# A change to a kernel

A Trainium2 kernel in raw Bass. Each change is traced through the code before it is run; then its result is given, and at the end why.

## The inputs

From the reference program:

~~~python
D_MODEL = 1024
BATCH = 1
SEQ = 256
DEPTH = 2
GRID_W = 64
CTX_LEN = 256
HEAD_DIM = 64
ATT_WIDTH = D_MODEL // 2
ML_WIDTH = D_MODEL // 4
POOL_WIDTH = D_MODEL - ATT_WIDTH - ML_WIDTH
MIX_WIDTH = ATT_WIDTH + ML_WIDTH + POOL_WIDTH
ATT_HEADS = ATT_WIDTH // HEAD_DIM
ATT_KV_HEADS = ATT_HEADS // 4
KV_WIDTH = ATT_KV_HEADS * HEAD_DIM
ML_HEADS = ML_WIDTH // HEAD_DIM
POOL_WINDOWS = (2, 4, 8, 16)
POOL_GROUPS = len(POOL_WINDOWS)
POOL_GROUP_DIM = POOL_WIDTH // POOL_GROUPS
N_GATES = 4 * ML_HEADS
IN_SPLITS = (ATT_WIDTH, KV_WIDTH, KV_WIDTH, ML_WIDTH, ML_WIDTH, ML_WIDTH, ML_WIDTH, N_GATES, POOL_WIDTH)
IN_WIDTH = sum(IN_SPLITS)
IN_OFFSETS = tuple(int(o) for o in np.cumsum(IN_SPLITS)[:-1])
D_FF = -(-8 * D_MODEL // (3 * 256)) * 256
Q_BLOCK = 128
CHUNK = 128
ROPE_THETA = 10000.0
EPS = 1e-6
F32 = jnp.float32
DEPTH_2 = 1
NORM_EPS = 1e-6
D_FF_2 = 2816
ATTN_HEAD_DIM = 64
ATTN_HEADS_PER_GROUP = 4
ATTN_GROUPS = ((128, 1), (512, 4), (2048, 16))
def setup_inputs(seed=0):
    out = dict(first_inputs(seed))
    for name, value in second_inputs(seed + 1).items():
        if name != "x":
            out[name + "_2"] = value
    return out
def setup_inputs(seed=0):
    import zlib
    import numpy as np
    out = dict(_drawn_inputs(seed))
    spreads = {}
    factors = {'q_norm': 8.0,
     'k_norm': 8.0,
     'ml_norm': 7.679,
     'gate_bias_2': 4.885,
     'rwkv_w2_2': 8.0,
     'rwkv_a0_2': 4.299,
     'rwkv_a2_2': 4.651,
     'rwkv_k_k_2': 5.367,
     'rwkv_k_a_2': 3.812,
     'rwkv_ln_w_2': 4.188,
     'rwkv_ln_b_2': 8.0,
     'ffn2_norm_2': 3.095}
    for name, (base, spread) in spreads.items():
        noise = np.random.default_rng([zlib.crc32(name.encode()), seed]).standard_normal(out[name].shape)
        drawn = base * np.exp(spread * noise) if base else spread * noise
        out[name] = jnp.asarray(drawn.astype(out[name].dtype))
    for name, factor in factors.items():
        out[name] = (out[name] * factor).astype(out[name].dtype)
    return out
~~~

## The kernel

This version passes the check below. Parts that the changes do not touch are left out, as marked.

~~~python
from contextlib import ExitStack
import numpy as np
import concourse.bass as bass
from concourse import mybir
F32 = mybir.dt.float32
F32R = mybir.dt.float32r
ALU = mybir.AluOpType
ACT = mybir.ActivationFunctionType
AX = mybir.AxisListType.X
P = 128
D = 1024
KT = D // P
T = 256
TA = 2 * T
HD = 64
# ... lines 16 to 28 left out
UNIT = 2048
TPU = UNIT // P
RING = 3
W_SLOTS = 3
# ... lines 33 to 37 left out
def constant_table():
# ... lines 39 to 58 left out
    half = HD // 2
    f32 = np.float32
    inv = (1.0 / (f32(10000.0) ** (np.arange(0, half, 2, dtype=f32) / f32(half)))).astype(f32)
# ... lines 62 to 99 left out
    for l in range(LEVELS):
        b = 1 << l
        low = (s // (2 * b) == t // (2 * b)) & (s % (2 * b) >= b) & (t % (2 * b) < b)
        lev.append(low)
        levT.append((s // (2 * b) == t // (2 * b)) & (t % (2 * b) >= b) & (s % (2 * b) < b))
# ... lines 105 to 141 left out
for _l in range(DEPTH):
    PHASES += [(f"ada{_l}", "raw", [UNIT] * (ADA_UNITS if _l == 0 else ADA_FIRST)), (f"tma{_l}", "split", [KT // 2 * TMA] * 2),
               (f"fm{_l}", "split", [UNIT] * 4 + [UNIT // 2, UNIT]), (f"tmb{_l}", "split", [KT // 2 * TMB] * 2),
               (f"out{_l}", "split", [UNIT] * 4)] + ffn_units(_l)
PHASES += ffn_units(2) + [("qk", "split", [UNIT] * 6), ("v", "split", [KT // 2 * 384] * 4), ("rkv", "split", [UNIT] * 7 + [UNIT // 2] + [UNIT] * 6),
# ... lines 147 to 155 left out
def fill_pieces(l):
# ... lines 157 to 164 left out
    for tt, (lo, hi) in ((0, a), (1, a), (0, b), (1, b), (2, a), (3, a), (2, b), (3, b)):
        out.append(("tmb", lo * 2 // KT, tt, lo, hi, 0, lo > 0))
    return out
FILL = [fill_pieces(l) for l in range(DEPTH)]
# ... lines 169 to 174 left out
def fill_last_step(l, phase, i):
    return max([step_of(l, x) for x, p in enumerate(FILL[l]) if p[:2] == (phase, i)], default=-1)
# ... lines 177 to 179 left out
UNITS, FIRST_OF_KIND = [], {}
_count = {"split": 0, "raw": 0}
def load_next(name, i):
    kind = KIND[name]
    if i == 0:
        FIRST_OF_KIND[name] = _count[kind]
    UNITS.append((name, i, COLUMNS[name][i], kind, _count[kind]))
# ... lines 187 to 195 left out
for _l in range(DEPTH):
    load_all(f"tma{_l}")
# ... lines 198 to 224 left out
GROUPS, FIRST_GROUP = [], {}
def groups(name, n, banks, act, dve, at=None):
    FIRST_GROUP[name] = len(GROUPS)
    for x in range(n):
        bank = (GROUPS[-1][0] + GROUPS[-1][1]) % 4 if GROUPS else 0
        bank += -bank % banks
        GROUPS.append((bank % 4 if at is None else at[x % len(at)], banks, act, dve))
# ... lines 232 to 237 left out
for _l in range(DEPTH):
    groups(f"tma{_l}", 1, 4, 1, 1)
# ... lines 240 to 248 left out
FIRST_GROUP["qk"] = FIRST_GROUP["qk_0"]
# ... lines 250 to 255 left out
ACT_EMPTIED = np.cumsum([g[2] for g in GROUPS]).tolist()
DVE_EMPTIED = np.cumsum([g[3] for g in GROUPS]).tolist()
BEFORE = [max([x for x in range(g) if GROUPS[x][0] < GROUPS[g][0] + GROUPS[g][1] and GROUPS[g][0] < GROUPS[x][0] + GROUPS[x][1]],
              default=None) for g in range(len(GROUPS))]
def fill_group(l, x):
    phase, i, m = FILL[l][x][:3]
    done = [p[:2] + ((p[2],) if p[4] - p[3] < KT else ()) for p in FILL[l] if p[-1]]
    return FIRST_GROUP[f"fill{l}"] + (done.index(("tmb", 1, m)) if phase == "tmb" else
                                      next(y for y, d in enumerate(done) if d[:2] == (phase, i) and d[2:] in ((), (m,))))
RELEASE, _own = [], 0
for _u in SPLIT_UNITS:
# ... lines 267 to 272 left out
    if _kt:
        _tiles = min((_i + 1) * TPU, KT * _kt)
        _end = FIRST_GROUP[_n] + _tiles // _kt - 1 if _tiles % _kt == 0 else None
    elif _n[:3] == "tma" or _n == "v":
        _end = FIRST_GROUP[_n] + _i // 2 if _i % 2 else None
    elif _n[:2] == "fm" and _i < FILL_FROM:
        _end = FIRST_GROUP[f"{_n}_{_i}"]
# ... lines 280 to 285 left out
    elif _n == "attn_up":
        _end = FIRST_GROUP[_n] + 3
    else:
        _end = FIRST_GROUP[_n] + _i
    if _end is None:
        _own += 1
    RELEASE.append(("unit", _own) if _end is None else ("group", _end + 1))
SLOT, HAD = [], []
_last = [None] * (W_SLOTS + 1)
for _s, _u in enumerate(SPLIT_UNITS):
    _n, _i = UNITS[_u][:2]
    _free = 2 if (_n[:2] == "fm" and _i >= FILL_FROM) or _n[:3] == "tmb" else W_SLOTS
    _slot = min(range(_free), key=lambda j: -1 if _last[j] is None else _last[j])
    if _n[:3] == "tma" or (_n[:2] == "fm" and _i < FILL_FROM):
        _slot = {"tma": (0, 1), "fm": (2, 0)}[_n[:-1]][_i]
    if _n in ("attn_up", "rwkv_out"):
        _slot = W_SLOTS if _n == "attn_up" else _i % W_SLOTS
    SLOT.append(_slot)
    HAD.append(_last[_slot])
# ... lines 305 to 309 left out
SUMS_DONE = [sum(x is not None for x in SUMS[:r + 1]) for r in range(len(SUMS))]
# ... lines 311 to 317 left out
def build(nc, dram, out):
    ctx = ExitStack()
    with ctx:
# ... lines 321 to 346 left out
        H_MIX = GATE2 + KT * T
# ... lines 348 to 367 left out
        h_mix = over("h_mix", H_MIX, [KT, 2, T])
# ... lines 369 to 373 left out
        ps = ctx.enter_context(nc.psum_tensor("ps", [P, 8, 512], F32))
# ... lines 375 to 393 left out
        par_in, const_in, first_in, x_in, second_in, lora2_in = (sem(f"{x}_in") for x in ("par", "const", "first", "x", "second", "lora2"))
# ... lines 395 to 397 left out
        group_done, act_emptied, dve_emptied = sem("group_done"), sem("act_emptied"), sem("dve_emptied")
# ... lines 399 to 450 left out
        def act_split(act, upto):
            while split_upto["act"] < min(upto, len(SPLIT_UNITS)):
                s = split_upto["act"]
                u = SPLIT_UNITS[s]
                cols = UNITS[u][2]
                act.wait_ge(loaded[u % RING], 16 * (u // RING + 1))
                if HAD[s] is not None:
                    kind, count = RELEASE[HAD[s]]
                    act.wait_ge(group_done if kind == "group" else unit_done, count)
                act.activation(slots[SLOT[s]][:, 0, 0:cols], ring[:, u % RING, 0:cols], ACT.Copy).then_inc(w_high, 1)
                split_upto["act"] += 1
        def dve_split(dve, upto):
            while split_upto["dve"] < min(upto, len(SPLIT_UNITS)):
                s = split_upto["dve"]
                u = SPLIT_UNITS[s]
                cols = UNITS[u][2]
                dve.wait_ge(w_high, s + 1)
                dve.tensor_tensor(slots[SLOT[s]][:, 1, 0:cols], ring[:, u % RING, 0:cols], slots[SLOT[s]][:, 0, 0:cols],
                                  ALU.subtract).then_inc(w_low, 1)
                split_upto["dve"] += 1
        def pe_weights(pe, s):
            pe.wait_ge(w_low, s + 1)
        def pe_group(pe, g):
            if (b := BEFORE[g]) is not None:
                if ACT_EMPTIED[b]:
                    pe.wait_ge(act_emptied, ACT_EMPTIED[b])
                if DVE_EMPTIED[b]:
                    pe.wait_ge(dve_emptied, DVE_EMPTIED[b])
            return GROUPS[g][0]
        def weight_tile(pe, o, s, at, cols, high, low, first, final):
            pe.matmul(o, slots[SLOT[s]][:, 0, at:at + cols], high, start=first, stop=False)
            pe.matmul(o, slots[SLOT[s]][:, 0, at:at + cols], low, start=False, stop=False)
            return pe.matmul(o, slots[SLOT[s]][:, 1, at:at + cols], high, start=False, stop=final)
        def token_tile(pe, o, s, at, cols, high, low, first, final):
            pe.matmul(o, high, slots[SLOT[s]][:, 0, at:at + cols], start=first, stop=False)
            pe.matmul(o, high, slots[SLOT[s]][:, 1, at:at + cols], start=False, stop=False)
            return pe.matmul(o, low, slots[SLOT[s]][:, 0, at:at + cols], start=False, stop=final)
        def pe_residual(pe, phase, h, c0, n, kt, norm=None, order=None, first=0, late=None):
            s0, g0 = FIRST_OF_KIND[phase], FIRST_GROUP[phase]
            order = order or list(range(kt))
            for m in range(KT):
                bank = GROUPS[g0 + m][0] if first and m < 2 else pe_group(pe, g0 + m)
                for x, k in enumerate(order):
                    if first and m < 2 and x < kt - first:
                        continue
                    if late is not None and (m, k) == (0, late[0]):
                        pe.wait_ge(*late[1:])
                    t = m * kt + x
                    if t % TPU == 0:
                        pe_weights(pe, s0 + t // TPU)
                    mm = weight_tile(pe, ps[:, bank, 0:n], s0 + t // TPU, t % TPU * P, P, h[:, k, 0, c0:c0 + n],
                                     h[:, k, 1, c0:c0 + n], x == 0, x == kt - 1)
                    if x == kt - 1:
                        mm.then_inc(group_done, 1)
                    elif t % TPU == TPU - 1:
                        mm.then_inc(unit_done, 1)
            if norm is not None and norm not in LATE:
                pe_square_sums(pe, norm)
        def dve_residual(dve, phase, c0, n, gates, norm=None):
# ... lines 510 to 516 stand in the diff
                    x = xT[:, m, c0 + lo:c0 + hi]
                    if phase[:5] in ("down2", "down3"):
                        y = stage_buf[:, m % 2, 0:T]
                        link(dve.scalar_tensor_tensor(out=y, in0=ps[:, bank, lo:hi], scalar=s, in1=rstd[:, 0:T], op0=ALU.mult, op1=ALU.mult))
                        ins = dve.tensor_tensor(x, x, y, ALU.add)
                        continue
                    ins = dve.scalar_tensor_tensor(out=x, in0=ps[:, bank, lo:hi], scalar=s, in1=x, op0=ALU.mult, op1=ALU.add)
                ins.then_inc(dve_emptied, 1)
                if norm in LATE and m >= 1:
# ... lines 526 to 536 stand in the diff
                    act.wait_ge(dve_emptied, DVE_EMPTIED[g0 + m])
# ... lines 538 to 543 stand in the diff
        def act_square(act, r, m):
            c0, n = NORMS[r]
            if r and m == 0:
                act.wait_ge(norm_sum, SUMS_DONE[r - 1])
            elif m >= 3 and r == 0:
                act.wait_ge(first_add, m - 2)
            elif m >= 3:
                act.wait_ge(norm_add, ADDS * (SUMS[r] - 1) + m - 2)
            at = square_at(r, m)
            ins = act.activation(square[:, at, 0:n], xT[:, m, c0:c0 + n], ACT.Square, scale=1.0 / 32)
            if r == 4:
                ins = act.activation(square[:, at, T:TA], xT[:, m, T:TA], ACT.Square, scale=late_root[:, m:m + 1])
# ... lines 556 to 595 left out
        def dve_norm(dve, r, dst, scale, low=None, before=None):
# ... lines 597 to 599 left out
            if before is not None:
                before()
            per = n // T
            def low_part(m):
                h, shift = low
                for x, (lo, hi) in enumerate(norm_pieces(r)):
                    dve.wait_ge(h_high, H_DONE[r] + m * per + x + 1)
                    src, high, o = dst(m, lo, hi), h[:, m, 0, lo:hi], h[:, m, 1, lo:hi]
                    if shift is None:
                        ins = dve.tensor_tensor(o, src, high, ALU.subtract)
                    else:
                        ins = dve.scalar_tensor_tensor(out=o, in0=src, scalar=shift(m, x), in1=high, op0=ALU.add, op1=ALU.subtract)
                    ins.then_inc(h_low, 1)
            first = FIRST_OF_KIND[f"tma{r // 2}"] if r in (0, 2) else None
            for m in range(KT + 1):
# ... lines 615 to 618 left out
                if first is not None and m == 0:
                    dve_split(dve, first + 1)
                    low_part(0)
                elif m >= 1 and low is not None and (first is None or m > 1):
                    low_part(m - 1)
                if first is not None and m == 2:
                    dve_split(dve, first + 2)
        def act_high(act, r, src, h, shift):
            for m in range(KT):
                for x, (lo, hi) in enumerate(norm_pieces(r)):
                    act.wait_ge(norm_x, NORM_X[r] + m * (NORMS[r][1] // T) + x + 1)
                    if shift is None:
                        ins = act.activation(h[:, m, 0, lo:hi], src(m, lo, hi), ACT.Copy)
                    else:
                        ins = act.activation(h[:, m, 0, lo:hi], src(m, lo, hi), ACT.Identity, bias=shift(m, x))
                    ins.then_inc(h_high, 1)
        def gain_of(norm, m):
            return late_gain[:, m:m + 1] if norm == 4 else C("ffn2_norm", m)
        def dve_late_gains(dve):
            dve.tensor_tensor(late_gain[:, :], C("final_norm", 0, KT), C("ffn1_norm", 0, KT), ALU.mult)
            link(dve.tensor_scalar(late_root[:, :], C("final_norm", 0, KT), 1.0 / 32, None, ALU.mult))
        def dve_late_low(dve, norm, m):
            dve.wait_ge(h_high, H_DONE[LATE[norm]] + m + 1)
            dve.scalar_tensor_tensor(out=h_lat[:, m, 1, :], in0=xT[:, m, T:TA], scalar=gain_of(norm, m), in1=h_lat[:, m, 0, :],
                                     op0=ALU.mult, op1=ALU.subtract).then_inc(h_low, 1)
        late_v, late_rt, up_scaled = sem("late_v"), sem("late_rt"), sem("up_scaled")
        def act_late_root(act, norm):
            if norm == 4:
                act.wait_ge(norm_sum, SUMS_DONE[4])
                act.activation(rstd[:, T:TA], ps[:, 5, 0:T], ACT.Sqrt, bias=eps_col[:, 0:1])
# ... lines 649 to 651 left out
            else:
                act_root(act, norm)
        def dve_late_root(dve, norm):
            dve.wait_ge(norm_rt, SUMS[norm] + 1)
            if norm == 4:
# ... lines 657 to 663 left out
        def pe_h_tile(pe, r, k):
            pe.wait_ge(h_low, H_DONE[r] + (k + 1) * (NORMS[r][1] // T))
# ... lines 666 to 674 left out
        def h2_tile(m, lo, hi):
            return h2[:, m, lo:hi]
        def ffn_operands(r):
            return (hidden_both, h_both, TA, 0) if r == 0 else (hidden_lat, h_lat, T, T)
        AHEAD = W_SLOTS - 1
        h_gated = sem("h_gated")
        def hidden_done(r, x, f):
            return sum(FT for y in range(r)) + sum(FFN_PARTS[r][:x]) + f
        def pe_ffn(pe, r, norm, next_norm):
            hidden, h, n, c0 = ffn_operands(r)
            for x, f in enumerate(FFN_PARTS[r]):
# ... lines 686 to 697 stand in the diff
                            pe_square_sums(pe, {2: 4, 3: 7}[r])
                    mm.then_inc(group_done, 1)
                    if r == 0:
                        tile = hidden_done(0, x, i)
                        if 1 <= tile <= ADA_UNITS - ADA_FIRST:
                            pe.wait_ge(ada_rows, ADA_UNITS + max(ada_at_tile(tile - 1).stop, 0))
                            pe_ada_sums(pe, tile - 1)
                        for a in ada_at_tile(tile):
                            pe_ada_unit(pe, ADA_UNITS + a)
                if r == 0 and x == len(FFN_PARTS[0]) - 1:
                    pe_ada_fold(pe, ADA_UNITS + ADA_FIRST - 1)
                pe.wait_ge(h_gated, hidden_done(r, x, f - 2))
                final = x == len(FFN_PARTS[r]) - 1
                pe_residual(pe, f"down{r}_{x}", hidden, 0, n, f, next_norm if final else None,
                            late=(f - 2, h_gated, hidden_done(r, x, f)))
        def up_banks(g, n):
            bank = GROUPS[g][0]
            return (ps[:, bank, 0:n], ps[:, bank + 1, 0:n]) if n == TA else (ps[:, bank, 0:n], ps[:, bank, n:2 * n])
        def act_ffn(act, r, next_norm):
            _, _, n, c0 = ffn_operands(r)
            for x, f in enumerate(FFN_PARTS[r]):
                up = f"up{r}_{x}"
                for i in range(f):
                    g = FIRST_GROUP[up] + i
                    act_split(act, FIRST_OF_KIND[up] + i + 1 + AHEAD)
                    act.wait_ge(group_done, g + 1)
# ... lines 724 to 737 left out
        def dve_ffn(dve, r, gates, next_norm):
            hidden, _, n, c0 = ffn_operands(r)
            for x, f in enumerate(FFN_PARTS[r]):
                up = f"up{r}_{x}"
                for i in range(f):
                    g = FIRST_GROUP[up] + i
                    dve_split(dve, FIRST_OF_KIND[up] + i + 1 + AHEAD)
                    t = stage_buf[:, i % 2, 0:n]
                    if x and i == 0:
                        dve.wait_ge(group_done, g + 1)
                    if r >= 2:
                        if i == 0:
                            dve_late_root(dve, {2: 4, 3: 7}[r])
                        dve.wait_ge(group_done, g + 1)
# ... lines 752 to 829 left out
        HALF = KT // 2
# ... lines 831 to 835 left out
        def pool_ada(pool):
# ... lines 837 to 840 left out
            for n in range(2 * units):
# ... lines 842 to 847 left out
                half = w.rearrange("p (k c) -> p k c", k=HALF)
                plink(pool.tensor_tensor(half, half, c, ALU.mult))
# ... lines 850 to 877 left out
        def fm_out(layer, i, m):
            _, n = unit_tokens(layer, FM_ORDER[i][1])
            bank = GROUPS[FIRST_GROUP[f"fm{layer}_{i}"]][0]
            return ps[:, bank + m, 0:n] if n == TA else ps[:, bank, m * n:(m + 1) * n]
        def pe_project(pe, layer):
            s0, g = FIRST_OF_KIND[f"tma{layer}"], FIRST_GROUP[f"tma{layer}"]
            bank = pe_group(pe, g)
            for k in range(KT):
                s = s0 + 2 * k // KT
                if k % (KT // 2) == 0:
                    pe_weights(pe, s)
                pe_h_tile(pe, 2 * layer, k)
# ... lines 890 to 895 left out
            mm.then_inc(group_done, 1)
            for i, (tile, full) in enumerate(FM_ORDER[:FILL_FROM]):
                c0, n = unit_tokens(layer, full)
                s = FIRST_OF_KIND[f"fm{layer}"] + i
                pe_group(pe, FIRST_GROUP[f"fm{layer}_{i}"])
                pe_weights(pe, s)
                for m in range(2):
                    for k in range(KT):
                        mm = weight_tile(pe, fm_out(layer, i, m), s, (m * KT + k) * P, P, h_in[:, k, 0, c0:c0 + n],
# ... lines 905 to 907 left out
                mm.then_inc(group_done, 1)
# ... lines 909 to 913 left out
            last = FIRST_GROUP[f"fill{layer}"] - 1
# ... lines 915 to 932 left out
        def evacuate_project(eng, copy, mine, split, layer, me, gate_rows):
            s0, g = FIRST_OF_KIND[f"fm{layer}"], FIRST_GROUP[f"tma{layer}"]
            split(eng, s0 + 1)
            eng.wait_ge(group_done, g + 1)
            bank = GROUPS[g][0] + 2 * me
            half = tm[:, 2 * me:2 * me + 2, :]
            copy(half[:, :, MG:AV], ps[:, bank:bank + 2, MG - 4:AV - 4])
            for tt in range(2):
                ins = copy(half[:, tt, MV:MG].rearrange("p (h c) -> p h c", h=4)[:, :, 0:HD],
                           ps[:, bank + tt, 0:4 * HD].rearrange("p (h c) -> p h c", h=4))
            ins.then_inc(mine, 1)
            split(eng, s0 + 2 + (me == 0))
            gate_rows(eng, layer)
            for i, (tile, full) in enumerate(FM_ORDER[:FILL_FROM]):
                c0, n = unit_tokens(layer, full)
                g = FIRST_GROUP[f"fm{layer}_{i}"]
                high = proj_part[:, tile, c0:c0 + n]
                if me == 0:
                    eng.wait_ge(group_done, g + 1)
                    copy(proj[:, tile + 1, c0:c0 + n], fm_out(layer, i, 1)).then_inc(mine, 1)
                    eng.activation(high, fm_out(layer, i, 0), ACT.Copy).then_inc(mq_high, 1)
                else:
                    eng.wait_ge(mq_high, 4 * layer + i + 1)
                    eng.tensor_tensor(beside(tile, c0, n), by_segment(fm_out(layer, i, 0)), by_segment(high), ALU.subtract).then_inc(mine, 1)
            if me == 0:
                split(eng, s0 + 4)
        def fill_upto(layer, step):
            return FIRST_OF_KIND[f"fm{layer}"] + FILL_FROM + sum(fill_split_step(layer, x) <= step for x in range(len(FILL_UNITS)))
        def pe_fill(pe, layer, x):
            phase, i, m, k0, k1, at, done = FILL[layer][x]
            s, g = FIRST_OF_KIND[f"{phase}{layer}"] + i, fill_group(layer, x)
            bank = GROUPS[g][0]
            if k0 == 0 and at == 0:
                pe_group(pe, g)
            pe_weights(pe, s)
            for k in range(k0, k1):
                if phase == "fm":
                    c0, n = unit_tokens(layer, FM_ORDER[i][1])
                    mm = weight_tile(pe, ps[:, bank, at:at + n], s, (m * KT + k) * P, P, h_in[:, k, 0, c0:c0 + n],
# ... lines 972 to 976 left out
            if done:
                mm.then_inc(group_done, 1)
            elif (phase, i, m) == ("tmb", 0, 3):
# ... lines 980 to 982 left out
        def act_fill_pieces(act, layer, pieces):
            for x in pieces:
                phase, i, m, k0, k1, at, done = FILL[layer][x]
                if not done:
                    continue
                g = fill_group(layer, x)
                act.wait_ge(group_done, g + 1)
                if phase == "tmb":
                    ins = act.activation(tm[:, m, AV:TM], ps[:, GROUPS[g][0], 0:TMB], ACT.Copy)
                else:
                    o = ps[:, GROUPS[g][0], 0:TA]
                    tile = FM_ORDER[i][0] + m
                    c0, n = unit_tokens(layer, FM_ORDER[i][1])
                    if at:
                        ins = act.activation(proj[:, tile - 1:tile + 1, c0:c0 + n],
                                             ps[:, GROUPS[g][0], :].rearrange("p (m t) -> p m t", m=2), ACT.Copy)
                    else:
                        ins = act.activation(proj[:, tile, c0:c0 + n], ps[:, GROUPS[g][0], 0:n], ACT.Copy)
# ... lines 1001 to 1082 left out
        at_s, at_max, at_exp, at_p, at_t, at_pt, at_o, at_high, at_out = (
            sem(f"at_{x}") for x in ("scores", "max", "exp", "probs", "turned", "probsT", "o", "high", "out"))
# ... lines 1085 to 1131 left out
        def act_attention(act, layer):
            units, base = attention_units(layer), AT_BASE[layer]
            n = len(units)
            for i in range(n + 5):
                if i == 4:
                    act_readout_high(act, layer)
                if i == 8:
                    act_split(act, FIRST_OF_KIND[f"out{layer}"] + 1)
# ... lines 1140 to 1158 left out
        def dve_attention(dve, layer):
            units, base = attention_units(layer), AT_BASE[layer]
            n = len(units)
            for i in range(n + 6):
                if i == 8:
                    dve_split(dve, FIRST_OF_KIND[f"out{layer}"] + 1)
# ... lines 1165 to 1186 left out
        pl_mean, pl_in, pl_y, pl_high, pl_low = (sem(f"pl_{x}") for x in ("mean", "in", "y", "high", "low"))
        def pool_segments(layer):
            return (0, 1) if layer < DEPTH - 1 else (1,)
        def pe_pool_means(pe, layer):
            last = FIRST_GROUP[f"out{layer}"] - 1
# ... lines 1192 to 1267 left out
        def pe_gate_rows(pe, layer):
            pe.wait_ge(act_emptied, ACT_EMPTIED[FIRST_GROUP[f"tma{layer}"]])
            pe.wait_ge(dve_emptied, DVE_EMPTIED[FIRST_GROUP[f"tma{layer}"]])
# ... lines 1271 to 1282 left out
        def pe_mlstm(pe, layer):
# ... lines 1284 to 1312 left out
            for h in range(4):
                hh = 4 * layer + h
                b = 64 * (h % 2)
                for s in range(4):
# ... lines 1317 to 1324 left out
                    high, low = (0, 1) if h < 2 else (1, 0)
                    pe.matmul(o, k[high], q[high], start=True, stop=False)
                    pe.matmul(o, k[high], q[low], start=False, stop=False)
                    pe.matmul(o, k[low], q[high], start=False, stop=True).then_inc(ml_s, 1)
# ... lines 1329 to 1362 left out
        def act_mlstm(act, layer):
# ... lines 1364 to 1378 left out
            for h in range(4):
                for s in range(4):
# ... lines 1381 to 1394 left out
                    act_split(act, fill_upto(layer, step))
# ... lines 1396 to 1415 left out
        ml_hsum, ml_sig, ml_ss, ml_rt, ml_mixed, ml_high = (sem(f"ml_{x}") for x in ("hsum", "sig", "ss", "rt", "mixed", "high"))
# ... lines 1417 to 1427 left out
        def dve_gate_rows(dve, layer):
# ... lines 1429 to 1437 left out
            dve_split(dve, FIRST_OF_KIND[f"fm{layer}"] + FILL_FROM + 1)
# ... lines 1439 to 1454 left out
        def dve_mlstm(dve, layer):
# ... lines 1456 to 1485 left out
            if layer == DEPTH - 1:
                dve_split(dve, FIRST_OF_KIND[f"fm{layer}"] + FILL_FROM + 2)
            log_weights(0)
            dve_split(dve, FIRST_OF_KIND[f"fm{layer}"] + FILL_FROM + 2)
            for n in range(16):
# ... lines 1491 to 1510 left out
                dve_split(dve, fill_upto(layer, n))
# ... lines 1512 to 1555 left out
        s_probs = [a(768) for _ in range(2)]
        s_probsT = [a(768) for _ in range(2)]
        a = Area(REST + 4 * T, FIXED)
        s_cos = [a(2 * T) for _ in range(2)]
        s_sin = [a(2 * T) for _ in range(2)]
        a = Area(REST + 24 * T, AREA)
        s_small = a(64).rearrange("p (k n) -> p k n", k=4)
        g_wc = a(2 * 8).rearrange("p (b j c) -> p b j c", b=2, j=2)
        k_a1 = a(8)
        a = Area(RPROJ, FREE2)
        ya = a(KT * T).rearrange("p (m t) -> p m t", t=T)
        a(KT * T)
# ... lines 1568 to 1592 stand in the diff
                    pe_rope(pe, i - 2)
            for c in range(2):
                bank = pe_group(pe, FIRST_GROUP["v"] + c)
                for k in range(KT):
                    s = FIRST_OF_KIND["v"] + 2 * c + 2 * k // KT
                    if k % (KT // 2) == 0:
                        pe_weights(pe, s)
                    for tt in range(2):
                        tok = slice(tt * P, (tt + 1) * P)
                        mm = token_tile(pe, ps[:, bank + tt, 0:384], s, k % (KT // 2) * 384, 384, h_mix[:, k, 0, tok],
                                        h_mix[:, k, 1, tok], k == 0, k == KT - 1)
# ... lines 1604 to 1607 left out
                mm.then_inc(group_done, 1)
                if c == 0:
                    pe_rope(pe, 5)
        def qk_emptied(eng, i):
            g = FIRST_GROUP["qk"] + i
            if GROUPS[g][2]:
# ... lines 1614 to 1635 left out
        def evacuate_qkv(eng, copy, mine, split, me, rope=None):
            for i in range(6):
                g = FIRST_GROUP["qk"] + i
                split(eng, FIRST_OF_KIND["qk"] + i + 1 + AHEAD)
                if GROUPS[g][2 + me]:
                    eng.wait_ge(group_done, g + 1)
                    copy(qkT[:, 2 * i:2 * i + 2, :], ps[:, GROUPS[g][0], :].rearrange("p (m t) -> p m t", t=T)).then_inc(mine, 1)
# ... lines 1643 to 1646 left out
            for c in range(2):
                g = FIRST_GROUP["v"] + c
                split(eng, FIRST_OF_KIND["v"] + 2 * c + 2 + AHEAD)
                if rope and c == 0:
                    rope(eng, 4)
                eng.wait_ge(group_done, g + 1)
                copy(vtm[:, me, c * 384:(c + 1) * 384], ps[:, GROUPS[g][0] + me, 0:384]).then_inc(mine, 1)
# ... lines 1654 to 1656 left out
        def dve_rkv(dve, i):
            g, tile = FIRST_GROUP["rkv"] + i, RKV_ORDER[i]
            n = min(2, R_TILES - tile)
            dve.wait_ge(act_emptied, ACT_EMPTIED[g])
            z = ps[:, GROUPS[g][0], 0:n * T].rearrange("p (m t) -> p m t", t=T)
# ... lines 1662 to 1669 left out
        def act_rkv(act, i):
            g = FIRST_GROUP["rkv"] + i
            n = min(2, R_TILES - RKV_ORDER[i])
            act.wait_ge(group_done, g + 1)
            if i >= 2:
                act.wait_ge(dve_emptied, DVE_EMPTIED[g - 2])
            act.activation(e_z[i % 2][:, 0:n, :], ps[:, GROUPS[g][0], 0:n * T].rearrange("p (m t) -> p m t", t=T), ACT.Copy)\
                .then_inc(act_emptied, 1)
        def act_lora_in(act):
            act.wait_ge(dve_emptied, DVE_EMPTIED[FIRST_GROUP["rkv"] + RKV_ORDER.index(RL + 2)])
# ... lines 1680 to 1690 left out
        def pe_dilated(pe, step):
# ... lines 1692 to 1713 left out
            if 3 <= step < len(S_UNITS) + 3:
# ... lines 1715 to 1718 left out
                if x == 0:
                    g = FIRST_GROUP["v"] + 1
# ... lines 1721 to 1762 left out
        def dve_dilated_out(dve):
            dve.wait_ge(at_o, SB + len(S_UNITS))
            high, low = (attn[:, :, x, :].rearrange("p m (q t) -> p q m t", q=2) for x in range(2))
            o = ps[:, 3, :].rearrange("p (q m t) -> p q m t", q=2, m=2)
            link(dve.tensor_copy(high, o))
            dve.tensor_tensor(low, o, high, ALU.subtract).then_inc(attn_done, 1)
        attn_done = sem("attn_done")
        def pe_second(pe):
            for x in range(RKV_LAST + 1):
                pe_dilated(pe, x)
                two_tiles(pe, "rkv", x, h_mix[:, :, 0], h_mix[:, :, 1])
# ... lines 1774 to 1783 left out
        def act_second(act):
            first = FIRST_OF_KIND["rkv"]
            for x in range(RKV_LAST + 1):
                act_split(act, min(first + x + 1 + AHEAD, first + RKV_LAST + 1))
                act_dilated(act, x)
                if x == len(S_UNITS):
# ... lines 1790 to 1792 left out
                    act.wait_ge(dve_emptied, DVE_EMPTIED[FIRST_GROUP["rkv"] + 1])
# ... lines 1794 to 1804 left out
        def dve_second(dve):
            first = FIRST_OF_KIND["rkv"]
            link(dve.tensor_scalar(k_a1, C("k_a", 0, 8), -1.0, 1.0, ALU.mult, ALU.add))
            for x in range(RKV_LAST + 2):
                dve_dilated(dve, x)
                dve_split(dve, min(first + x + 1 + AHEAD, first + RKV_LAST + 1))
# ... lines 1811 to 1835 left out
        (rw_tr, rw_taken, rw_gram, rw_gm, rw_aab, rw_T0, rw_X, rw_P, rw_Pc, rw_U, rw_T, rw_f, rw_fc, rw_z, rw_zc) = (
            sem(f"rw_{x}") for x in ("turned", "taken", "gram", "masked", "aab", "t_0", "x", "p", "p_sb", "tp", "t", "f",
                                     "f_sb", "z", "z_sb"))
        (rs_u, rs_U, rs_s, rs_st, rs_y, gn_y, gn_c, gn_sq, gn_ss, gn_rt, gn_n, gn_gate, gn_t, gn_out, gn_high, gn_done) = (
            sem(f"rs_{x}") for x in ("u", "u_sb", "s", "state", "y", "y_sb", "centred", "sq", "ss", "rt", "normed", "gate",
                                     "turned", "out", "high", "done"))
# ... lines 1842 to 1895 left out
        def pe_turn(pe, g):
# ... lines 1897 to 1907 left out
            else:
                pe.wait_ge(dve_emptied, DVE_EMPTIED[FIRST_GROUP["rkv"] + RKV_LAST])
# ... lines 1910 to 1935 left out
        def pe_level_p(pe, g, l):
            pe.wait_ge(rw_X, g * (LEVELS - 1) + l + 1)
            if l == 0:
                pe.wait_ge(rw_T0, g + 1)
            for half in range(2):
                n = (g * (LEVELS - 1) + l) * 2 + half
                if l >= 1:
                    pe.wait_ge(rw_T, n - 1)
                for q in range(4 * half, 4 * half + 4):
                    for p in range(2):
                        rows = slice(64 * p, 64 * p + 64)
                        mm = pe.matmul(ps[rows, 4 + half, (q % 4) * 64:(q % 4) * 64 + 64], g_X[rows, l, q, :], g_T[rows, q, 0, :],
                                       start=True, stop=True, skip_group_check=True)
                mm.then_inc(rw_P, 1)
        def pe_level_u(pe, g, l):
            if l == 0:
                pe.wait_ge(rw_taken, 4 * g + 4)
            for half in range(2):
                n = (g * (LEVELS - 1) + l) * 2 + half
                pe.wait_ge(rw_Pc, n + 1)
                for q in range(4 * half, 4 * half + 4):
                    o = (q % 4) * 128
                    for p in range(2):
                        rows = slice(64 * p, 64 * p + 64)
                        if l < LEVELS - 2:
                            pe.matmul(ps[rows, 6 + half, o:o + 64], g_T[rows, q, 1, :], g_P[rows, q, :],
                                      start=True, stop=True, skip_group_check=True)
                        mm = pe.matmul(ps[rows, 6 + half, o + 64:o + 128], g_P[rows, q, :], g_T[rows, q, 1, :],
# ... lines 1964 to 2111 left out
        def act_level(act, g, l):
            for half in range(2):
                n = (g * (LEVELS - 1) + l) * 2 + half
                act.wait_ge(rw_P, n + 1)
                act.activation(g_P[:, 4 * half:4 * half + 4, :], by_unit(ps[:, 4 + half, 0:256], 4), ACT.Copy).then_inc(rw_Pc, 1)
# ... lines 2117 to 2134 left out
        def act_rwkv(act):
            for g in range(RW_GROUPS):
# ... lines 2137 to 2157 left out
                else:
                    act.wait_ge(rw_aab, RW_GROUPS)
                    act_split(act, FIRST_OF_KIND["attn_up"] + 1)
# ... lines 2161 to 2170 left out
                else:
                    act_split(act, FIRST_OF_KIND["rwkv_out"] + 1)
                act.activation(eps_col[:, 4:5], eps_col[:, 0:1], ACT.Sigmoid)
                act_gate(act, 2 * g + 1)
                if more:
                    act_gate_high(act, 4 * g + 5)
            act_root_ready(act)
            act.wait_ge(rs_y, RW_GROUPS)
            act_output_squares(act, RW_GROUPS - 1)
            act_output_roots(act, RW_GROUPS - 1)
            act_split(act, FIRST_OF_KIND["rwkv_out"] + 2)
            act_output(act, RW_GROUPS - 1)
        def pool_rwkv(pool):
# ... lines 2184 to 2189 stand in the diff
        def dve_lengths(dve, g):
            dve.wait_ge(rw_ss, g + 1)
            dve.tensor_scalar(flat(e_rn), ps[:, 2, :], 1e-24, None, ALU.max).then_inc(rw_mx, 1)
        def dve_units(dve, g, j):
            dve.wait_ge(rw_rt, g + 1)
            link(dve.reciprocal(e_rn[:, j, :], e_rn[:, j, :]))
            link(dve.tensor_tensor(e_kk[:, j, :], e_kk[:, j, :], e_rn[:, j, :], ALU.mult))
        def dve_logs(dve, g):
            dve.wait_ge(rw_sig, 2 * g + 1)
            link(dve.tensor_tensor_scan(flat(e_ls), K("reset"), flat(e_sg), 0.0, ALU.mult, ALU.add))
            dve.tensor_tensor(e_lp, e_ls, e_sg, ALU.subtract)
# ... lines 2201 to 2229 left out
        def dve_masks(dve, g):
# ... lines 2231 to 2245 left out
            dve.tensor_tensor(g_T[:, :, 1, :], g_T[:, :, 1, :], all8(K("eye64")), ALU.add).then_inc(rw_T0, 1)
        def dve_level(dve, g, l):
            for half in range(2):
                n = (g * (LEVELS - 1) + l) * 2 + half
                dve.wait_ge(rw_U, n + 1)
                u = ps[:, 6 + half, :].rearrange("p (q x t) -> p q x t", q=4, x=2)
                t = g_T[:, 4 * half:4 * half + 4]
# ... lines 2253 to 2303 left out
        def dve_output_low(dve, g):
            high, low = (y[:, 2 * g:2 * g + 2, :] for y in (y_high, y_low))
            dve.wait_ge(gn_high, g + 1)
            dve.tensor_tensor(low, y_now, high, ALU.subtract).then_inc(gn_done, 1)
        def dve_rwkv(dve):
            for g in range(RW_GROUPS):
# ... lines 2310 to 2335 left out
                else:
                    dve_split(dve, FIRST_OF_KIND["attn_up"] + 1)
# ... lines 2338 to 2345 left out
                else:
                    dve_split(dve, FIRST_OF_KIND["rwkv_out"] + 1)
# ... lines 2348 to 2369 left out
            dve_split(dve, FIRST_OF_KIND["rwkv_out"] + 2)
            dve_output_low(dve, RW_GROUPS - 1)
        def pe_gate(pe, i, lo, hi):
            if lo == 0 and i:
                pe.wait_ge(gate_taken, i)
            for x in range(lo, hi):
# ... lines 2376 to 2379 left out
                o, high, low = ps[:, 3, m * T:(m + 1) * T], gate_high_part(j)[:, w], gate_low_part(j)[:, w]
                pe.matmul(o, high, h_mix[:, k, 0, :], start=(k == 0), stop=False)
                pe.matmul(o, high, h_mix[:, k, 1, :], start=False, stop=False)
                mm = pe.matmul(o, low, h_mix[:, k, 0, :], start=False, stop=(k == KT - 1))
# ... lines 2384 to 2391 left out
        mg_sum, mg_high, mg_low = (sem(f"mg_{x}") for x in ("sum", "high", "low"))
        def pe_merge(pe):
# ... lines 2394 to 2397 left out
            for i in range(4):
                s, g = FIRST_OF_KIND["attn_up"], FIRST_GROUP["attn_up"] + i
                bank = pe_group(pe, g)
                pe_weights(pe, s)
                if bank == 3:
                    pe.wait_ge(gate_taken, 2 * RW_GROUPS)
                for m in range(2):
                    for k in range(2):
                        mm = weight_tile(pe, ps[:, bank, m * T:(m + 1) * T], s, ((2 * i + m) * 2 + k) * P, P, attn[:, k, 0, :],
                                         attn[:, k, 1, :], k == 0, k == 1)
                mm.then_inc(group_done, 1)
# ... lines 2409 to 2411 left out
        def pe_merged_first(pe):
            s, g0 = FIRST_OF_KIND["w_o"], FIRST_GROUP["w_o"]
            for m in range(2):
                bank = pe_group(pe, g0 + m)
                pe_weights(pe, s)
                for k in range(KT - 2):
                    if m == 0 and k % 2 == 0:
                        pe.wait_ge(mg_low, k // 2 + 1)
                    weight_tile(pe, ps[:, bank, 0:T], s, (m * KT + k) * P, P, merged[:, k, 0, :], merged[:, k, 1, :], k == 0, False)
            pe.wait_ge(mg_low, 4)
        def pe_rwkv_out(pe):
            s0, g0 = FIRST_OF_KIND["rwkv_out"], FIRST_GROUP["rwkv_out"]
            def rows(i, m, lo, hi):
                for k in range(lo, hi):
                    mm = weight_tile(pe, ps[:, GROUPS[g0 + i][0], m * T:(m + 1) * T], s0 + i, (m * KT + k) * P, P,
                                     y_high[:, k, :], y_low[:, k, :], k == 0, k == KT - 1)
                return mm
            for i in range(4):
                if i != 1:
                    pe_group(pe, g0 + i)
                    pe_weights(pe, s0 + i)
                if i == 0:
                    rows(0, 0, 0, KT - 2)
                    pe_group(pe, g0 + 1)
                    pe_weights(pe, s0 + 1)
# ... lines 2437 to 2439 left out
                rows(i, 1, 0, KT).then_inc(group_done, 1)
        def act_merge(act):
            act.wait_ge(gn_done, RW_GROUPS)
            for i in range(4):
                act_split(act, FIRST_OF_KIND["rwkv_out"] + i + 1 + AHEAD)
                act.wait_ge(mg_sum, i + 1)
                act.activation(merged[:, 2 * i:2 * i + 2, 0, :], yr[:, 2 * i:2 * i + 2, :], ACT.Copy).then_inc(mg_high, 1)
        def dve_attn_up(dve, i):
            g = FIRST_GROUP["attn_up"] + i
            dve.wait_ge(gate_taken, 2 * RW_GROUPS)
            dve.wait_ge(group_done, g + 1)
            dve.tensor_tensor(ya[:, 2 * i:2 * i + 2, :], two(ps[:, GROUPS[g][0], :]), gate_out[0][:, 2 * i:2 * i + 2, :], ALU.mult)\
                .then_inc(dve_emptied, 1)
        def dve_merge(dve):
            dve_attn_up(dve, 2)
            dve_attn_up(dve, 3)
            for i in range(4):
                g = FIRST_GROUP["rwkv_out"] + i
                dve.wait_ge(group_done, g + 1)
                y = yr[:, 2 * i:2 * i + 2, :]
                dve.tensor_tensor(y, two(ps[:, GROUPS[g][0], :]), gate_out[1][:, 2 * i:2 * i + 2, :], ALU.mult).then_inc(dve_emptied, 1)
# ... lines 2461 to 2465 left out
                dve_split(dve, FIRST_OF_KIND["rwkv_out"] + i + 1 + AHEAD)
# ... lines 2467 to 2470 left out
        half = lambda m: [(0, T, 0.5)]
# ... lines 2472 to 2481 left out
        def _(pe):
            pe_ada(pe)
            for layer in range(DEPTH):
# ... lines 2485 to 2488 left out
                pe_residual(pe, f"out{layer}", mix, c0, n, KT, norm=2 * layer + 1, order=OUT_ORDER)
# ... lines 2490 to 2494 left out
            pe_merge(pe)
            pe_merged_first(pe)
            pe_residual(pe, "w_o", merged, 0, T, KT, norm=7, first=2)
            pe_ffn(pe, 3, 7, 8)
        @block.scalar
        def _(act):
            links["act"] = Chain(act, chains["act"])
            act.wait_ge(par_in, 16)
            act.activation(cond[:, :, 0:2], C("cond", 0, 16).rearrange("p (k s) -> p k s", s=2), ACT.Silu).then_inc(cond_ready, 1)
            act_ada(act)
            for layer in range(DEPTH):
# ... lines 2506 to 2512 stand in the diff
                act_attention(act, layer)
                act_residual(act, f"out{layer}", c0, n, norm=2 * layer + 1)
                act_root(act, 2 * layer + 1)
                if layer == 0:
                    act_high(act, 1, scaled_both, h_both, shift_of(0, 3, True))
                else:
                    act_high(act, 3, scaled_lat, h_lat, shift_of(1, 3, False))
                act_ffn(act, layer, 2 * layer + 2)
            act.dma_start(const[:, COMMON_N:COMMON_N + TWO_N], dram["const2"]).then_inc(second_in, 16)
            act_ffn(act, 2, 6)
            act_root(act, 6)
            act_high(act, 6, h2_tile, h_mix, None)
            evacuate_qkv(act, act_copy(act), act_emptied, act_split, 0)
# ... lines 2526 to 2528 left out
            act_residual(act, "w_o", T, T, norm=7)
# ... lines 2530 to 2532 left out
        def _(dve):
# ... lines 2534 to 2539 left out
            for layer in range(DEPTH):
# ... lines 2541 to 2549 left out
                evacuate_project(dve, dve_copy(dve), dve_emptied, dve_split, layer, 1, dve_gate_rows)
# ... lines 2551 to 2560 left out
            dve_ffn(dve, 2, half, 6)
            dve_norm(dve, 6, h2_tile, plain("mix_norm"), (h_mix, None))
            evacuate_qkv(dve, dve_copy(dve), dve_emptied, dve_split, 1, dve_rope)
# ... lines 2564 to 2567 left out
            dve_ffn(dve, 3, half, 8)
# ... lines 2569 to 2617 left out
def layout(i):
# ... lines 2619 to 2621 left out
    for l in range(DEPTH):
# ... lines 2623 to 2629 left out
        w[f"tma{l}"] = halves(np.concatenate([mv, mg], 1))
# ... lines 2631 to 2642 left out
    w["qk"] = joined(tiles(w2[:, :1536], P), 2)
# ... lines 2644 to 2693 left out
~~~

## The check

Each version is built for the chip and then run in the instruction-level simulator with its race detector on. The run must end, and the outputs must be finite and agree with the reference within bounds. A version can fail by a data race, a semaphore race, a deadlock, NaN or inf, wrong values, a read of memory that it has not written, or a refusal by the build. The simulator fills memory that was never written with NaN and refuses most reads of bytes that still belong to an earlier tile. The race detector takes semaphore waits and drains, with what follows from them, as order. Queue order serves between TensorE's matmuls and transposes, except in the row-tile case below; on another engine it does not order a compute instruction's write after an earlier compute instruction's read, whatever the distance. It also counts as data races, when nothing orders them, two engines on one PSUM bank and 32-partition quadrant, reads included; two matmuls from different row tiles of one tiling mode into one bank and quadrant; and two Pool instructions in which different Q7 cores both read or both write the same 16 partitions, the cores being counted from each operand's start partition. A wait on an engine's compute instruction covers its earlier compute instructions. Most reads of SBUF or PSUM bytes last written under another tensor's name are refused, padding included.

## Change 1, to the kernel above

~~~diff
--- before.py
+++ after.py
@@ -510,7 +510,8 @@
             s0, g0 = FIRST_OF_KIND[phase], FIRST_GROUP[phase]
             kt = FFN_PARTS[int(phase[4])][int(phase[6])] if phase[:4] == "down" else KT
             for m in range(KT):
-                dve_split(dve, s0 + ((m + 1) * kt - 1) // TPU + 1 + AHEAD)
+                if m < KT - 1 or norm is None:
+                    dve_split(dve, s0 + ((m + 1) * kt - 1) // TPU + 1 + AHEAD)
                 bank = GROUPS[g0 + m][0]
                 dve.wait_ge(group_done, g0 + m + 1)
                 for lo, hi, s in gates(m):
@@ -526,11 +527,14 @@
                     dve_late_low(dve, norm, m - 1)
             if norm in LATE:
                 dve_late_low(dve, norm, KT - 1)
+            if norm is not None:
+                dve_split(dve, s0 + (KT * kt - 1) // TPU + 1 + AHEAD)
         def act_residual(act, phase, c0, n, norm=None):
             s0, g0 = FIRST_OF_KIND[phase], FIRST_GROUP[phase]
             kt = FFN_PARTS[int(phase[4])][int(phase[6])] if phase[:4] == "down" else KT
             for m in range(KT):
-                act_split(act, s0 + ((m + 1) * kt - 1) // TPU + 1 + AHEAD)
+                if m < KT - 1 or norm is None:
+                    act_split(act, s0 + ((m + 1) * kt - 1) // TPU + 1 + AHEAD)
                 if norm is not None:
                     if m == KT - 1 and norm not in LATE:
                         act_root_ready(act)
@@ -538,6 +542,8 @@
                     act_square(act, norm, m)
                     if norm in LATE:
                         act.activation(h_lat[:, m, 0, :], xT[:, m, T:TA], ACT.Copy, scale=gain_of(norm, m)).then_inc(h_high, 1)
+            if norm is not None:
+                act_split(act, s0 + (KT * kt - 1) // TPU + 1 + AHEAD)
         norm_sq, norm_add, norm_sum, norm_rt, norm_x = (sem(f"norm_{x}") for x in ("sq", "add", "sum", "rt", "x"))
         h_high, h_low = sem("h_high"), sem("h_low")
         x_ready = sem("x_ready")
@@ -686,12 +692,29 @@
                 up = f"up{r}_{x}"
                 for i in range(f):
                     s, g = FIRST_OF_KIND[up] + i, FIRST_GROUP[up] + i
-                    bank = pe_group(pe, g)
+                    bank = GROUPS[g][0] if r == 1 and i == 1 else pe_group(pe, g)
                     pe_weights(pe, s)
+                    if r == 0 and x == 0 and i == 0:
+                        for k in range(KT):
+                            pe_h_tile(pe, norm, k)
+                            for half in range(2):
+                                mm = weight_tile(pe, ps[:, bank + half, 0:n], s, (half * KT + k) * P, P, h[:, k, 0, :], h[:, k, 1, :],
+                                                 k == 0, k == KT - 1)
+                        mm.then_inc(group_done, 1)
+                        continue
+                    if r == 1 and i == 0:
+                        pe_weights(pe, s + 1)
+                        second = pe_group(pe, g + 1)
+                        for k in range(KT):
+                            pe_h_tile(pe, norm, k)
+                            for y, b in ((0, bank), (1, second)):
+                                weight_tile(pe, ps[:, b, 0:n], s + y, k * P, P, h[:, k, 0, :], h[:, k, 1, :], k == 0, k == KT - 1)
                     for half in range(2):
+                        if r == 1 and i < 2 and half == 0:
+                            continue
                         o = ps[:, bank + half, 0:n] if n == TA else ps[:, bank, half * n:(half + 1) * n]
                         for k in range(KT):
-                            if x == 0 and i == 0 and half == 0:
+                            if r != 1 and x == 0 and i == 0 and half == 0:
                                 pe_h_tile(pe, norm, k)
                             mm = weight_tile(pe, o, s, (half * KT + k) * P, P, h[:, k, 0, :], h[:, k, 1, :], k == 0, k == KT - 1)
                         if r >= 2 and i == 0 and half == 0:
@@ -1568,25 +1591,36 @@
         yr = a(KT * T).rearrange("p (m t) -> p m t", t=T)
         a = Area(FREE2, FIXED)
         wa2, g2a, g2b = (a(D) for _ in range(3))
-        def two_tiles(pe, phase, i, high, low, norm=None, late=None):
+        def two_tiles(pe, phase, i, high, low):
             s, g = FIRST_OF_KIND[phase] + i, FIRST_GROUP[phase] + i
             bank = pe_group(pe, g)
             pe_weights(pe, s)
             tiles = 1 if UNITS[SPLIT_UNITS[s]][2] < UNIT else 2
             for m in range(tiles):
                 for k in range(KT):
-                    if norm is not None and m == 0:
-                        pe_h_tile(pe, norm, k)
-                    if late is not None and (m, k) == (0, late[0]):
-                        pe.wait_ge(*late[1:])
                     mm = weight_tile(pe, ps[:, bank, m * T:(m + 1) * T], s, (m * KT + k) * P, P, high[:, k, :], low[:, k, :],
                                      k == 0, k == KT - 1)
             mm.then_inc(group_done, 1)
         sr_rot, sr_cos, sr_out = (sem(f"sr_{x}") for x in ("rot", "cos", "out"))
         two = lambda v: v.rearrange("p (m t) -> p m t", t=T)
         def pe_qkv(pe):
+            s0, g0 = FIRST_OF_KIND["qk"], FIRST_GROUP["qk"]
+            banks = []
+            for i in range(2):
+                banks.append(pe_group(pe, g0 + i))
+                pe_weights(pe, s0 + i)
+            for k in range(KT):
+                pe_h_tile(pe, 6, k)
+                for i in range(2):
+                    weight_tile(pe, ps[:, banks[i], 0:T], s0 + i, k * P, P, h_mix[:, k, 0, :], h_mix[:, k, 1, :], k == 0, k == KT - 1)
+            for i in range(2):
+                for k in range(KT):
+                    mm = weight_tile(pe, ps[:, banks[i], T:2 * T], s0 + i, (KT + k) * P, P, h_mix[:, k, 0, :], h_mix[:, k, 1, :],
+                                     k == 0, k == KT - 1)
+                mm.then_inc(group_done, 1)
             for i in range(6):
-                two_tiles(pe, "qk", i, h_mix[:, :, 0], h_mix[:, :, 1], 6 if i == 0 else None)
+                if i >= 2:
+                    two_tiles(pe, "qk", i, h_mix[:, :, 0], h_mix[:, :, 1])
                 if i == 2:
                     pe.wait_ge(second_in, 16)
                 if i >= 2:
@@ -2184,6 +2218,8 @@
             for g in range(RW_GROUPS):
                 pool.wait_ge(rw_gm, g + 1)
                 for l in range(1, LEVELS):
+                    if l == 2:
+                        pool.wait_ge(rw_T0, g + 1)
                     pool.tensor_tensor(g_X[:, l - 1], g_gm[:, :, 192:256],
                                        K("levT")[:, l * 64:(l + 1) * 64].unsqueeze(1).broadcast_to([P, 8, 64]), ALU.mult)\
                         .then_inc(rw_X, 1)
@@ -2506,7 +2542,9 @@
                 c0, n = unit_tokens(layer, False)
                 if layer:
                     act_root(act, 2 * layer)
-                act_split(act, FIRST_OF_KIND[f"tma{layer}"] + 2)
+                    act_split(act, FIRST_OF_KIND[f"tma{layer}"] + 2)
+                else:
+                    act_split(act, FIRST_OF_KIND["tma0"] + 1)
                 act_high(act, 2 * layer, scaled_in, h_in, shift_of(layer, 0, True))
                 evacuate_project(act, act_copy(act), act_emptied, act_split, layer, 0, act_gate_rows)
                 act_mlstm(act, layer)
~~~

### Trace

1. Hunks in order.
   - `dve_residual`: the m = 7 `dve_split` moves behind the loop when `norm` is given. It touches w_high, w_low and the slots.
   - `act_residual`: the same for `act_split`, now behind the squares.
   - `pe_ffn`: r = 0, first tile, runs both halves per k in two banks. For r = 1, tiles 0 and 1 share a k loop over `bank` and `second`.
   - `two_tiles` loses `norm` and `late`, and `pe_qkv` runs the first halves of qk 0 and qk 1 together.
   - `pool_rwkv`: adds `rw_T0` wait at l = 2.
   - Scalar block, layer 0: `act_split(... "tma0" + 2)` becomes `+ 1`.

2. Residual splits. Does PE lack a unit for its last group? With kt = 8 and TPU = 16, m = 6 gives (56-1)//16 + 1 + 2 = 6 units, and m = 7 gives 63//16 + 3 = 6 as well. Nothing moves for `out` and `w_o`. If a down part has kt = 11, m = 6 gives 76//16 + 3 = 7 units, while group 7 needs 87//16 + 1 = 6. PE is supplied through the last group by `AHEAD`, which is W_SLOTS - 1 = 2.

3. Order of the moved splits against the norm. ACT runs its squares first and splits afterwards. DVE's trailing split waits for `w_high` after its last residual add (and its late lows), so everything ACT's squares need from DVE in that loop has been issued. PE finishes the residual groups from units already split. A slot release is a group or unit done of the phase itself or of an earlier one, which PE reaches. The sources of `norm_add` are left out, so nothing further is claimed there.

4. `pe_ffn`, r = 0, tile 0. Both halves go to `bank` and `bank + 1`, which `up_banks` reads for n = TA. Each bank has its own start at k = 0 and stop at k = 7. The Trainium skill's PSUM page says `first_mm` clears bits in only the bank being written, so two open groups in two banks do not disturb each other. One `group_done` follows, and `continue` skips only the ada tail. For tile = hidden_done(0, 0, 0) = 0, the test `1 <= tile` was false already, but `for a in ada_at_tile(tile)` is also skipped at tile 0. `ada_at_tile` is left out; whether it is empty at 0 cannot be read here. The sums run for `tile - 1` from tile 1, with `max(....stop, 0)`, which hints that early ranges can be empty.

5. `pe_ffn`, r = 1. At i = 0, half 0 of both tiles goes to columns 0:T of two banks. Half 1 of tile 0 then starts in `bank` at columns T:2T. Its start clears that bank's bits, but half 0 has already stopped and keeps its data. Tile 1 takes `GROUPS[g][0]`, skips half 0 and runs half 1 in `second`. Every tile increments `group_done` once. Does a later part x break? The condition has no x, so unit `s + 1` is needed at i = 0. ACT's `i + 1 + AHEAD` = 3 units are requested before its wait on `group_done`, and the down loop before already reaches two units ahead. `pe_group(pe, g + 1)` waits for the previous user of that bank, an earlier group unless tile 0 shared the bank; with `(GROUPS[-1][0] + GROUPS[-1][1]) % 4` it does not, as far as the printed allocator line shows.

6. `pe_qkv`. Units qk 0 and qk 1 lie within the two units ahead of the last down2 unit, so both are split before the norm tiles. Columns 0:T are filled per k, then T:2T, then one increment each in order 0, 1. The loop for i >= 2 keeps the old body. `two_tiles(pe, "rkv", ...)` passes no removed argument.

7. `pool_rwkv`. The wait for `rw_T0` >= g + 1 comes after level 1's `rw_X` increment. `pe_level_p` with l = 0 needs `rw_X` of one level only, and `rw_T0` is incremented at the end of `dve_masks`. Those inner lines are left out; the printed ones show no wait of DVE on a later `rw_X`.

8. Layer 0 on ACT. What splits `tma0` unit 1 now? `FIRST_OF_KIND["tma0"]` = f. ACT runs `act_split(f + 1)`, which makes only unit f, then the whole `act_high(act, 0, ...)`, then `evacuate_project`, whose `split(eng, s0 + 1)` covers unit f + 1. `act_high` is printed whole and holds no split. It waits for `norm_x` >= NORM_X[0] + m * (n / T) + x + 1 for each m from 0 to 7.

9. DVE at the same time, in `dve_norm` with r = 0: `first = FIRST_OF_KIND["tma0"]`.
   - m = 0: `dve_split(dve, first + 1)` waits for `w_high` >= f + 1, which ACT gives; then `low_part(0)` waits for `h_high` of tile 0, given.
   - m = 1: no split or low.
   - m = 2: `low_part(1)` passes; then `dve_split(dve, first + 2)` waits for `w_high` >= f + 2.
   
   That increment comes only from ACT's split of unit f + 1, now behind all of `act_high`.

10. Can ACT get there? It needs `norm_x` for tiles 3 to 7. Lines 615 to 618, which hold the per-tile product, are left out. But the loop `for m in range(KT + 1)` with `low_part(m - 1)` one trip later shows one tile per trip on DVE, so after m = 2 only tiles 0 to 2 exist. ACT stops at m = 3 waiting for DVE, and DVE stops at m = 2 waiting for ACT's `w_high`. Before the change ACT had split both units ahead of `act_high`, which broke the circle. An earlier ACT split inside `act_ada` could save it, but no printed line shows one. Layer 1 keeps `+ 2` and is free of it.

11. Weighing. The matmul reorderings stay in separate banks and keep their counts; the ada skip at tile 0 is open but comes later. The cyclic wait of steps 8 to 10 is met at the very first norm and on every schedule. The forecast is a hang, with ACT in `act_high` at tile 3 and DVE in `dve_split` of the second `tma0` unit.

Verdict before the run: it deadlocks (chance of passing: 12 in 100).

### Result

The version deadlocked.

~~~text
DeadlockException: Deadlock detected!
simulate(): machine quiescent with 76 timeline(s) still parked — deadlock:
  core 0 I-13963: parked on SemWait { wait: SyncWait { sync_type: semaphore, id: 131, ant_name: Some("norm_x"), wait_mode: sem_ge_imm, wait_value: Some(7), wait_reg: None }, receive_overhead_ns: 8 }
  core 0 I-16312: parked on SemWait { wait: SyncWait { sync_type: semaphore, id: 111, ant_name: Some("w_high"), wait_mode: sem_ge_imm, wait_value: Some(2), wait_reg: None }, receive_overhead_ns: 7 }
[cut]
~~~

## Trying a fix

Steps 8 to 10 found it: ACT parks at `norm_x` >= 7, tile 3's first piece, DVE at `w_high` >= 2, the second `tma0` unit. The list is cut. ACT must split that unit before tile 3; after tile 1, `act_high` still starts with one unit split.

~~~diff
--- before.py
+++ after.py
@@ -639,4 +639,6 @@
                         ins = act.activation(h[:, m, 0, lo:hi], src(m, lo, hi), ACT.Identity, bias=shift(m, x))
                     ins.then_inc(h_high, 1)
+                if r == 0 and m == 1:
+                    act_split(act, FIRST_OF_KIND["tma0"] + 2)
         def gain_of(norm, m):
             return late_gain[:, m:m + 1] if norm == 4 else C("ffn2_norm", m)
~~~

ACT reaches the new split with `norm_x` at 4, which DVE gives before its own second split, and after the `h_high` that `low_part(1)` awaits. `w_high` then reaches 2 and DVE goes on. Order and counts of splits stay the same, since `act_split` continues from `split_upto`. The remaining risk is a second fault behind the hang: the ada work skipped at tile 0 of `pe_ffn`, or the reordered feed-forward and qk groups. Chance of passing: 82 in 100.

The patched version passed the check.

The pass confirms that splitting the second unit after tile 1 cures the hang; no chip ran the patched version. "ACT must split that unit before tile 3" holds only while DVE keeps its split at `m == 2`; moving that split behind the loop would be another way by the printed code, and was not run. Reading 7 as tile 3, and `norm_x` at 4, rest on left-out lines. The patch gives up deferring the split past tiles 2 to 7. No run tested the other hunks alone.

## Why change 1 failed

Two in-order queues hang when each holds, behind its own wait, the increment that the other waits for. The rule comes from the code: ACT's second split feeds DVE's, and DVE's later tiles feed `act_high`. Before the change, `+ 2` put both splits ahead of `act_high`, so DVE's wait was already served. The code gives a chip the same waits, so it would hang too (not run).

The trace in hindsight. The trace's forecast was right, and steps 8 to 10 decided it. Step 10 rested on the left-out per-tile lines and on `act_ada` not splitting the second `tma0` unit; the message agrees with both. The `ada_at_tile` skip at tile 0 (step 4) was left open, as were the left-out lines in steps 3 and 7. The patched version keeps those hunks and passes, which settles them together for the simulator.

To carry over. When an increment is moved later on one engine, as with a split here, find every wait for it on the other engines, and check whether the work now ahead of it waits, directly or through a further engine, for anything that stands behind one of those waits.
